# A change to a kernel

A Trainium2 kernel in raw Bass. Each change is traced through the code before it is run; then its result is given, and at the end why.

## The inputs

From the reference program:

~~~python
D_MODEL = 1024
BATCH = 1
SEQ = 512
DEPTH = 1
CHUNK = 64
EPS = 1e-6
RWKV_HEAD = 64
RWKV_HEADS = 8
RWKV_WIDTH = RWKV_HEADS * RWKV_HEAD
DECAY_LORA = 64
ICLR_LORA = 64
GATE_LORA = 128
GN_EPS = 64e-5
MLSTM_HEADS = 4
MLSTM_DK = 64
MLSTM_DV = 128
MLSTM_QK = MLSTM_HEADS * MLSTM_DK
MLSTM_WIDTH = MLSTM_HEADS * MLSTM_DV
CONV_WIDTH = 4
GATE_SOFTCAP = 15.0
MIX_WIDTH = RWKV_WIDTH + MLSTM_WIDTH
RWKV_COLS = 3 * RWKV_WIDTH + DECAY_LORA + ICLR_LORA + GATE_LORA
MLSTM_COLS = 2 * MLSTM_QK + 2 * MLSTM_WIDTH + 2 * MLSTM_HEADS
IN_COLS = RWKV_COLS + MLSTM_COLS
N_GROUPS = 4
EXPERTS_PER_GROUP = 8
N_EXPERTS = N_GROUPS * EXPERTS_PER_GROUP
TOP_K = 2
D_EXPERT = 256
D_CONV = D_MODEL
CONV_WIDTH_2 = 31
SSM_EXPAND = 2
D_INNER = SSM_EXPAND * D_MODEL
HEAD_DIM = 64
N_SSM_HEADS = D_INNER // HEAD_DIM
D_STATE = 128
SSM_CONV_WIDTH = 4
D_XBC = D_INNER + 2 * N_GROUPS * D_STATE
D_FF = ((8 * D_MODEL // 3 + 255) // 256) * 256
NORM_EPS = 1e-6
LN_EPS = 1e-5
def setup_inputs(seed=0):
    out = dict(first_inputs(seed))
    for name, value in second_inputs(seed + 1).items():
        if name != "x":
            out[name + "_2"] = value
    return out
def setup_inputs(seed=0):
    import zlib
    import numpy as np
    out = dict(_drawn_inputs(seed))
    spreads = {}
    factors = {'ada_b': 4.462,
     'mix_norm_w': 7.935,
     'rwkv_w_up': 22.04,
     'rwkv_k_k': 200.0,
     'rwkv_k_a': 4.494,
     'rwkv_gn_w': 64.0,
     'rwkv_gn_b': 200.0,
     'mlstm_conv_b': 200.0,
     'mlstm_i_b': 64.0,
     'mlstm_hn_w': 64.0,
     'ffn_norm_w': 31.816,
     'moe_b_group': 64.0,
     'moe_b_router': 64.0,
     'b_ada_mix_2': 5.571,
     'conv_dw_b_2': 8.0,
     'conv_ln_w_2': 3.976,
     'conv_ln_b_2': 35.732,
     'ssm_conv_b_2': 8.0,
     'd_skip_2': 8.0,
     'ssm_norm_w_2': 3.068,
     'b_ada_ffn_2': 4.781,
     'rwkv_w0': 8.0,
     'mlstm_conv_w': 8.0,
     'mlstm_f_b': 8.0}
    for name, (base, spread) in spreads.items():
        noise = np.random.default_rng([zlib.crc32(name.encode()), seed]).standard_normal(out[name].shape)
        drawn = base * np.exp(spread * noise) if base else spread * noise
        out[name] = __import__('jax').numpy.asarray(drawn.astype(out[name].dtype))
    for name, factor in factors.items():
        out[name] = (out[name] * factor).astype(out[name].dtype)
    return out
~~~

## The kernel

This version passes the check below. Parts that the changes do not touch are left out, as marked.

~~~python
from contextlib import ExitStack
import numpy as np
import concourse.bass as bass
from concourse import mybir
ALU = mybir.AluOpType
ACT = mybir.ActivationFunctionType
F32 = mybir.dt.float32
F32R = mybir.dt.float32r
AX = mybir.AxisListType
P = 128
T = 512
D = 1024
# ... lines 13 to 27 left out
NE = 32
# ... lines 29 to 37 left out
TAPS = 31
UP = 30
COLUMNS = [
# ... lines 41 to 45 left out
    ("mlstm_f_b", 1), ("conv_dw_w_2", TAPS * 8), ("conv_dw_b_2", 8), ("conv_ln_w_2", 8),
# ... lines 47 to 54 left out
CONSTS = [
    ("ident", 128), ("ones", 128), ("head_ones", 128), ("strict64", 64), ("causal64", 64), ("eye64", 64), ("spare", 64),
    ("causal", 128), ("levels", 6 * 128), ("reset64", T), ("reset128", T),
    ("rank_ids", 64), ("rank4", 4), ("rank8", 8), ("half_col", 2), ("slot_values", 16),
]
CON, NCON = {}, 0
# ... lines 61 to 77 left out
GOES_ON = {
# ... lines 79 to 93 left out
    "pair_acs_done": ("moe_w7", 256),
# ... lines 95 to 118 left out
    "later": ("x_landed", 32),
# ... lines 120 to 231 left out
def two_block_program(nc, x_d, w_d, mod_w_d, c_d, col_d, con_d, sma_d, lora_d, combine_d, h_d, y_d, x_kept_d, out_d):
    with ExitStack() as ctx:
        signals = {}
        def S(name):
            while name in GOES_ON:
                name = GOES_ON[name][0]
            if name not in signals:
                signals[name] = ctx.enter_context(nc.semaphore(name))
            return signals[name]
        def at_count(name, n):
            semaphore = S(name)
            while name in GOES_ON:
                name, before = GOES_ON[name]
                n = n + before
            return semaphore, n
# ... lines 247 to 280 left out
        def constant(name, i=0, n=P, rows=P):
            return con[0:rows, CON[name] + i * n:CON[name] + i * n + n]
        def row_to_all(row, rows, lo=0):
            i = CON["ident"] + row
            return con[lo:lo + rows, i:i + 1].broadcast_to([rows, P])
        def row_to_half(row, rows):
            i = CON["ident"] + row
            return con[0:rows, i:i + 1].broadcast_to([rows, 64])
        ident, ones, head_ones = constant("ident"), constant("ones"), constant("head_ones")
# ... lines 290 to 371 left out
        def pe_gate_rows(pe, mm, take):
            out = take(("gate_cols",), ("gate_cols", 5))
            pe.wait_ge(*at_count("m_weights", 3))
            for i, row in enumerate((g_row, k_row)):
                for tt in range(TT):
                    c = (i * TT + tt) * MH
                    mm(out[:, c:c + MH], m_rows(row, tt * P, P), ident[0:MH, 0:MH])
# ... lines 379 to 492 left out
        def dve_q_k(dve):
            dve.wait_ge(*at_count("pads", 1))
            for tap in range(4):
                for t in range(4):
                    src = m_proj[:, t, PAD - 3 + tap:PAD - 3 + tap + T]
                    w = column("mlstm_conv_w", 4 * tap + t)
                    if tap == 0:
                        dve.wait_ge(*at_count("m_proj", t + 1))
                        dve.tensor_scalar(q_k[:, t, :], src, w, None, ALU.mult).then_inc(S("m_conv"), 1)
                    else:
                        dve.wait_ge(*at_count("m_conv", 4 * (tap - 1) + t + 1))
                        dve.scalar_tensor_tensor(q_k[:, t, :], src, w, q_k[:, t, :], ALU.mult, ALU.add).then_inc(S("m_conv"), 1)
        def dve_gate_rows(dve, steps):
            dve.wait_ge(*at_count("forget", 1))
            steps.mark(dve.tensor_tensor_scan(m_rows(b_row), constant("reset128", 0, T, MH), m_rows(f_row), 0.0, ALU.mult, ALU.add))
# ... lines 508 to 530 left out
        def dve_gate_cols(dve):
# ... lines 532 to 554 left out
            for tt in range(TT):
                dve.wait_ge(*at_count("decay", tt + 1))
                dve.tensor_tensor(decay[:, tt, :].rearrange("p (h t) -> p h t", h=MH), decay[:, tt, :].rearrange("p (h t) -> p h t", h=MH),
                                  constant("causal").rearrange("p (a t) -> p a t", a=1).broadcast_to([P, MH, P]), ALU.mult).then_inc(S("decay_masked"), 1)
# ... lines 559 to 632 left out
        def pe_rwkv(pe, mm, flip, take, out_half):
# ... lines 634 to 676 left out
            def level_zero(k):
# ... lines 678 to 680 left out
                def plain(x, q, rows, half, c, i):
                    return mm(out[x][rows, c], ident[rows, half], level_t[rows, q, c])
                def turned(x, q, rows, half, c, i):
                    return mm(out[x][rows, 256 + i * 64:256 + i * 64 + 64], level_t[rows, q, c], ident[rows, half])
# ... lines 685 to 753 left out
            for two in range(2):
                out = [take(("w_t", two, c), ("w_t", 2 * two + c + 1)) for c in range(2)]
                for a in range(2):
                    for i in range(4):
                        for par in range(2):
                            q, h = 4 * two + 2 * a + par, 2 * i + par
# ... lines 760 to 833 left out
        def act_rwkv(act, steps, upper_out):
# ... lines 835 to 896 left out
            for k in range(4):
                act.wait_ge(*at_count("mod_used", MOD_OUT))
                for x, q in enumerate(chains(k)):
                    act.wait_ge(*at_count("u_done", 2 * k + x + 1))
                    act.activation(u_tok[:, q // 2, :].rearrange("p (n two d) -> p n two d", n=4, two=2)[:, :, q % 2, :],
                                   four(bank[at[("u", q)]][:, 0:256]), ACT.Copy).then_inc(S("u"), 1)
            for two in range(2):
                for c in range(2):
                    act.wait_ge(*at_count("w_done", 2 * two + c + 1))
                    into = w_t[:, :, two * 256:two * 256 + 256].rearrange("p n (a c t) -> p n a c t", a=2, c=2)[:, :, :, c, :]
                    act.activation(into, bank[at[("w_t", two, c)]][:, :].rearrange("p (a n t) -> p n a t", a=2, n=4), ACT.Copy).then_inc(S("w_t"), 1)
# ... lines 908 to 956 left out
        def dve_rwkv(dve, steps, modulate, mod_bias, half_add):
# ... lines 958 to 961 left out
            for n in range(RW):
                dve.wait_ge(*at_count("rate", n + 1))
                dve.tensor_tensor_scan(sums[:, n, :], constant("reset64", 0, T), rate[:, n, :], 0.0, ALU.mult, ALU.add).then_inc(S("rate_sums"), 1)
# ... lines 965 to 997 left out
            def masked(kind, q, into, mask):
                out = bank[at[(kind, q)]][:, :].rearrange("p (i h t) -> p i h t", i=2, h=4)
                m = constant(mask, 0, 64).rearrange("p (a t) -> p a t", a=1).broadcast_to([P, 4, 64])
                dve.wait_ge(*at_count("pairs_done", (0 if kind == "ab" else 8) + q + 1))
                if kind == "ab":
                    m = constant(mask, 0, 64).rearrange("p (a t) -> p a t", a=1).broadcast_to([P, 8, 64])
# ... lines 1004 to 1016 left out
            eye = constant("eye64", 0, 64).rearrange("p (a t) -> p a t", a=1).broadcast_to([P, 8, 64])
# ... lines 1018 to 1048 left out
            for c in range(2 * TT):
# ... lines 1050 to 1054 left out
                for par in range(2):
                    by_par = lambda x: x.rearrange("p (n two d) -> p n two d", n=4, two=2)[:, :, par, :]
# ... lines 1057 to 1086 left out
        def pool_rwkv(pool, steps, lower_out):
            for l in range(6):
                for k in range(4):
                    for x, q in enumerate(chains(k)):
# ... lines 1091 to 1096 left out
                        pool.tensor_tensor(four(level_t[:, q, :]), four(ab[:, q, 0:256]),
                                           constant("levels", l, 64).rearrange("p (a t) -> p a t", a=1).broadcast_to([P, 4, 64]), ALU.mult).then_inc(S("level"), 1)
# ... lines 1099 to 1154 left out
        def pe_moe(pe, mm, flip, take, unit, freed):
# ... lines 1156 to 1166 left out
            for tt in range(TT):
                last = mm(out[:, tt * 36:tt * 36 + 36], router_t[0:36, tt * P:tt * P + P], ident[0:36, 0:36], False, True)
# ... lines 1169 to 1173 left out
            mm(out[:, 0:P], constant("causal"), assigned[:, :, :].rearrange("p t e -> p (t e)"), True, False)
            for tt in range(TT):
                later = TT - tt
                last = mm(out[:, P - NE * (later - 1):P + NE].rearrange("p (t e) -> p t e", e=NE), ones,
                          assigned[:, tt:tt + 1, :].broadcast_to([P, later, NE]), False, tt == TT - 1)
# ... lines 1179 to 1203 left out
        def pe_dense(pe, mm, weights):
            pe.wait_ge(*at_count("combine", 1))
            for tt in range(TT):
                last = mm(bank[4][0:NE, tt * P:tt * P + P], combine[:, tt, :], ident)
# ... lines 1208 to 1273 left out
        def dve_moe(dve, steps):
# ... lines 1275 to 1299 left out
            first_max(one_group[:, :, :], gl, gm, constant("rank4", 0, 4), NG)
# ... lines 1301 to 1304 left out
            first_max(first[:, :, :], chosen[:, :, :], m1, constant("rank8", 0, 8), EG)
            step(dve.scalar_tensor_tensor(ranked[:, :, :], first[:, :, :], -3.0e38, chosen[:, :, :], ALU.mult, ALU.add))
            step(dve.tensor_reduce(m2, ranked[:, :, :], AX.X, ALU.max))
            first_max(second[:, :, :], ranked[:, :, :], m2, constant("rank8", 0, 8), EG)
# ... lines 1309 to 1315 left out
            for v in range(2):
                of = constant("slot_values", v, 2 * TT).rearrange("p (t a) -> p t a", a=1).broadcast_to([P, 2 * TT, NE])
# ... lines 1318 to 1323 left out
            dve.tensor_tensor(slot_of[:, :, :], constant("rank_ids", 0, CAP_E).rearrange("p (a n) -> p a n", a=1).broadcast_to([P, 2 * TT, CAP_E]),
# ... lines 1325 to 1569 left out
        later_r = halves("later", "con", CON["strict64"], P)
        ident_r = halves("ident_r", "con", CON["eye64"], P)
        acs_r = halves("acs_r", "con", CON["reset128"], T)
        head_r = halves("head_r", "con", CON["rank_ids"], NE)
        two_heads_r = [halves("two_heads0", "con", CON["head_ones"], P), halves("two_heads1", "sma", T, P)]
        G_UNITS = 14
        X_ORDER = (4, 5, 0, 1, 2, 3)
        DT, DTW, ACS = range(3)
        def ssm_col(which, tt, g):
            c = (which * TT + tt) * NE + SH * g
            return ssm_cols[:, c:c + SH]
        def channel(g, i):
            return 4 * g + i if i < 4 else (16 if i == 4 else 20) + g
        def n_ssm_conv(g, r, tap):
            return 24 * g + 8 * (r // 2) + 2 * tap + r % 2 + 1
        def pe_mix2(pe, mm, flip, take, project, project_both, norm_add, rotation):
            h_tiles = [(mix_h_hi_r[:, k, :], hT_r[:, k, :]) for k in range(KD)]
            def unit_in(g, u):
                if u < 4:
                    i = u // 2
                    if u % 2 == 0:
                        project(("conv_a", g, i), ("conv_y", 2 * (g * TAPS + TAPS - 1) + i + 1), h_tiles, None, None, 6 + i)
                    else:
                        project(("conv_b", g, i), ("conv_gate", 2 * g + i + 1), h_tiles, None, None)
                elif u < 8:
                    project(("z", g, u - 4), ("z", 4 * g + u - 3), h_tiles, None, None)
                else:
                    project(("xbc", g, X_ORDER[u - 8]), ("xbc_raw", 6 * g + u - 7), h_tiles, None, None)
            def group_sum(g):
                out = take(("group_sum", g), ("group_mean", g + 1))
                for j in range(4):
                    pe.wait_ge(*at_count("group_square", 4 * g + j + 1))
                    last = mm(out[:, :], ones, xbc_of[g % 2][:, j, :], j == 0, j == 3)
                last.then_inc(S("group_sum_done"), 1)
            def b_and_c(g):
                b, c = xbc_of[g % 2][:, 4, :], xbc_of[g % 2][:, 5, :]
                out = take(("b_tok", g), ("b_tok", g + 1))
                pe.wait_ge(*at_count("xbc", 6 * g + 1))
                for tt in range(TT):
                    last = flip(out[:, tt * P:tt * P + P], b[:, tt * P:tt * P + P])
                last.then_inc(S("b_turned"), 1)
                out = take(("cb", g), ("cb", g + 1))
                pe.wait_ge(*at_count("xbc", 6 * g + 2))
                for tt in range(TT):
                    last = mm(out[:, tt * P:tt * P + P], b[:, tt * P:tt * P + P], c[:, tt * P:tt * P + P])
                last.then_inc(S("cb_done"), 1)
            def turn_x(g, tt):
                out = take(("x_tok", g, tt), ("x_tok", 7 * g + min(2 * tt + 2, 7)))
                pe.wait_ge(*at_count("xbc", 6 * g + 6))
                for i in range(4):
                    last = flip(out[:, i * P:i * P + P], xbc_of[g % 2][:, i, tt * P:tt * P + P])
                last.then_inc(S("x_turned"), 1)
            def new_state(g, tt):
                out = take(("states", g, tt), ("states", 3 * g + tt + 1))
                pe.wait_ge(*at_count("b_tok", g + 1))
                pe.wait_ge(*at_count("x_tok", 7 * g + 2 * tt + 2))
                mm(out[:, :], b_tok2[:, tt, :], x_w[:, tt % 2, :]).then_inc(S("states_done"), 1)
            def all_acs(g, j):
# ... lines 1628 to 1641 stand in the diff
                for tt in range(1, TT):
                    last = mm(out[:, tt * P:tt * P + P], states[:, tt - 1, j * P:j * P + P], xbc_of[g % 2][:, 5, tt * P:tt * P + P])
                last.then_inc(S("y_off_done"), 1)
            def diag(g, j):
                n = 4 * g + j
                out = take(("y_diag", n), ("y_skip", n + 1))
                pe.wait_ge(*at_count("seg", 2 * n + 2))
                for tt in range(TT):
                    for o in range(2):
                        h = 2 * j + o
                        last = mm(out[64 * o:64 * o + 64, tt * P:tt * P + P], x_dt[:, tt, h * 64:h * 64 + 64], seg[(2 * n + o) % 4][:, tt * P:tt * P + P])
                        if tt == TT - 1:
                            last.then_inc(S("y_diag_done"), 1)
            pe.wait_ge(*at_count("dt_lo", 1))
            out = take(("dt",), ("dt_raw", 1))
            def dt_rows(k):
                hi, lo = h_tiles[k]
                mm(out[0:NE, :], dt_hi_r[:, k, :], hi, k == 0, False)
                mm(out[0:NE, :], dt_lo_r[:, k, :], hi, False, False)
                last = mm(out[0:NE, :], dt_hi_r[:, k, :], lo, False, k == KD - 1)
                if k == KD - 1:
                    last.then_inc(S("dt_done"), 1)
            project_both([(("conv_a", 0, 0), ("conv_y", 2 * (TAPS - 1) + 1), 6), (("conv_b", 0, 0), ("conv_gate", 1), None)],
                         h_tiles, "norm_mix2_h", dt_rows)
            for u in range(2, 8):
                unit_in(0, u)
            out = take(("ssm_cols",), ("ssm_cols", 2))
            pe.wait_ge(*at_count("rows", 2))
            for which, row in ((DT, row_dt), (DTW, row_dtw), (ACS, row_acs)):
                for tt in range(TT):
                    c = (which * TT + tt) * NE
                    mm(out[:, c:c + NE], row[0:NE, tt * P:tt * P + P], ident[0:NE, 0:NE])
            mm(out[:, 3 * P:4 * P], ones[0:NE, :], last_rows[0:NE, :]).then_inc(S("ssm_cols_done"), 1)
            for u in range(8, G_UNITS):
                unit_in(0, u)
            for g in range(NG - 1):
                for u in range(4):
                    unit_in(g + 1, u)
                if g:
                    group_sum(g - 1)
                b_and_c(g)
                turn_x(g, 0)
                for tt in range(TT - 1):
                    unit_in(g + 1, 4 + tt)
                    new_state(g, tt)
                    turn_x(g, tt + 1)
                if g == 0:
                    pe.wait_ge(*at_count("ssm_cols", 2))
                    pe.wait_ge(*at_count("later", 5))
                all_acs(g, 0)
                unit_in(g + 1, 7)
                off(g, 0)
                all_acs(g, 1)
                for j in range(4):
                    unit_in(g + 1, 8 + j)
                    diag(g, j)
                    if j < 3:
                        off(g, j + 1)
                    if j < 2:
                        all_acs(g, j + 2)
                unit_in(g + 1, 12)
                unit_in(g + 1, 13)
            rotation[0] = 8
            g = NG - 1
            conv_tiles = [(conv_hi_r[:, k, :], conv_y_r[:, k, :]) for k in range(KD)]
            def gate_conv(n):
                project(("g_conv", n), ("sig", n + 1), h_tiles, None, None)
            def conv_out(n):
                project(("conv_out", n), ("merge_conv", n + 1), conv_tiles, "conv_lo", list(range(1, KD + 1)) if n == 0 else None)
            gate_conv(0)
            gate_conv(1)
            group_sum(g - 1)
            out = take(("ln_mean",), ("ln_centred", KD))
            pe.wait_ge(*at_count("conv_y", KD * TAPS))
            for k in range(KD):
                last = mm(out[:, :], ones, conv_y[:, k, :], k == 0, k == KD - 1)
            last.then_inc(S("ln_mean_done"), 1)
            gate_conv(2)
            gate_conv(3)
            b_and_c(g)
            turn_x(g, 0)
            gate_conv(4)
            new_state(g, 0)
            turn_x(g, 1)
            out = take(("ln_var",), ("ln_log", 1))
            for k in range(KD):
                pe.wait_ge(*at_count("ln_square", k + 1))
                last = mm(out[:, :], ones, ln_square[:, k, :], k == 0, k == KD - 1)
            last.then_inc(S("ln_var_done"), 1)
            gate_conv(5)
            new_state(g, 1)
            turn_x(g, 2)
            gate_conv(6)
            new_state(g, 2)
            turn_x(g, 3)
            all_acs(g, 0)
            gate_conv(7)
            off(g, 0)
            all_acs(g, 1)
            for j in range(4):
                conv_out(j)
                diag(g, j)
                if j < 3:
# ... lines 1745 to 1763 left out
        def act_mix2(act, steps):
# ... lines 1765 to 1781 left out
                after("z", g, i)
                act.activation(y_ssm[:, 4 * g + i, :], bank[at[("z", g, i)]][:, :], ACT.Silu).then_inc(S("z"), 1)
            def raw_out(g, r):
                i = X_ORDER[r]
                after("xbc", g, i)
                if g:
                    act.wait_ge(*at_count("xbc_conv", n_ssm_conv(g - 1, r, 3)))
                elif r == 0:
                    act.wait_ge(*at_count("pads2", 1))
                act.activation(xbc_raw[:, i, PAD:TP], bank[at[("xbc", g, i)]][:, :], ACT.Copy).then_inc(S("xbc_raw"), 1)
            def xbc_silu(g, *turns):
                for r in turns:
                    i = X_ORDER[r]
                    x = xbc_of[g % 2][:, i, :]
                    act.wait_ge(*at_count("xbc_conv", n_ssm_conv(g, r, 3)))
                    act.activation(x, x, ACT.Silu, bias=column("ssm_conv_b_2", channel(g, i))).then_inc(S("xbc"), 1)
            def squares(g):
                for j in range(4):
                    act.wait_ge(*at_count("y_gated", 4 * g + j + 1))
                    act.activation(xbc_of[g % 2][:, j, :], y_ssm[:, 4 * g + j, :], ACT.Square).then_inc(S("group_square"), 1)
            def mean_out(g):
                act.wait_ge(*at_count("group_sum_done", g + 1))
                if g:
                    act.wait_ge(*at_count("y_ssm", 4 * g))
                act.activation(group_gain, bank[at[("group_sum", g)]][:, :], ACT.Identity, bias=column("eps_norm"), scale=1 / 512).then_inc(S("group_mean"), 1)
            def gain_out(g):
                act.wait_ge(*at_count("group_mean", g + 1))
                steps.mark(act.activation(group_gain, group_gain, ACT.Ln))
                steps.wait()
                act.activation(group_gain, group_gain, ACT.Exp, scale=-0.5).then_inc(S("group_gain"), 1)
            def b_out(g):
                act.wait_ge(*at_count("b_turned", g + 1))
                if g:
                    act.wait_ge(*at_count("states_done", 3 * g))
                act.activation(b_tok2[:, :, :].rearrange("p a b -> p (a b)"), bank[at[("b_tok", g)]][:, :], ACT.Copy).then_inc(S("b_tok"), 1)
            def decays(g, j):
                n = 4 * g + j
                if j == 1 and g < NG - 1:
                    act.wait_ge(*at_count("conv_u", 2 * (g + 1) + 2))
                for o in range(2):
                    m = 2 * n + o
                    act.wait_ge(*at_count("acs_done", m + 1))
                    if m >= 4:
                        act.wait_ge(*at_count("y_diag_done", m - 3))
                    for tt in range(TT):
                        last = act.activation(seg[m % 4][:, tt * P:tt * P + P], bank[at[("acs", m)]][:, tt * P:tt * P + P], ACT.Exp,
                                              bias=ssm_col(ACS, tt, g)[:, m % SH:m % SH + 1], scale=-1.0)
                    last.then_inc(S("seg_exp"), 1)
                act.wait_ge(*at_count("pair_acs_done", n + 1))
                if n >= 2:
                    act.wait_ge(*at_count("y_sum", n - 1))
                act.activation(exp_acs[n % 2], bank[at[("exp_acs", n)]][:, :], ACT.Exp, scale=-1.0).then_inc(S("exp_acs"), 1)
# ... lines 1834 to 1841 stand in the diff
            act.activation(a_pos[0:NE, :], column("a_log_2", 0, NE), ACT.Exp).then_inc(S("a_pos"), 1)
            act.wait_ge(*at_count("dt_done", 1))
            act.wait_ge(*at_count("norm_mix2_h", KD))
            act.activation(row_dt[0:NE, :], bank[at[("dt",)]][0:NE, :], ACT.Identity, bias=column("dt_bias_2", 0, NE)).then_inc(S("dt_raw"), 1)
            act.wait_ge(*at_count("dt_raw", 1))
            act.wait_ge(*at_count("kept_stored", 16))
            steps.mark(act.activation(row_tmp[0:NE, :], row_dt[0:NE, :], ACT.Abs))
            steps.wait()
            steps.mark(act.activation(row_tmp[0:NE, :], row_tmp[0:NE, :], ACT.Exp, scale=-1.0))
            steps.wait()
            act.activation(row_tmp[0:NE, :], row_tmp[0:NE, :], ACT.Ln, bias=column("one", rows=NE)).then_inc(S("dt_log"), 1)
            act.wait_ge(*at_count("later", 3))
            two_heads(0)
            two_heads(1)
            after("conv_a", 0, 0)
            act.wait_ge(*at_count("end_arg", 1))
            act.activation(row_tmp[0:NE, :], row_tmp[0:NE, :], ACT.Exp).then_inc(S("end_exp"), 1)
            gate_b(0, 0)
            after("conv_a", 0, 1)
            gate_b(0, 1)
            for i in range(4):
                z_out(0, i)
            raw_out(0, 0)
            act.wait_ge(*at_count("ssm_cols_done", 1))
            act.wait_ge(*at_count("ssm_cols", 1))
            act.activation(last_exp[:, :], bank[at[("ssm_cols",)]][:, 3 * P:4 * P], ACT.Exp, scale=-1.0).then_inc(S("ssm_cols"), 1)
            for r in range(1, 6):
                raw_out(0, r)
            for g in range(NG - 1):
                if g:
                    squares(g - 1)
                xbc_silu(g, 0, 1)
                after("conv_a", g + 1, 0)
                xbc_silu(g, 2, 3)
                upper_through(at[("unit", "conv_b", g + 1, 0)] + 1)
                xbc_silu(g, 4, 5)
                gate_b(g + 1, 0)
                after("conv_a", g + 1, 1)
                gate_b(g + 1, 1)
                if g:
                    mean_out(g - 1)
                b_out(g)
                for i in range(4):
                    z_out(g + 1, i)
                if g:
                    act.preload_act_table_set(LN_EXP)
                decays(g, 0)
                if g:
                    gain_out(g - 1)
                raw_out(g + 1, 0)
                for j in range(1, 4):
                    decays(g, j)
# ... lines 1894 to 1931 left out
            decays(g, 0)
            gain_out(g - 1)
            after("conv_out", 0)
            for j in range(1, 4):
                decays(g, j)
                after("conv_out", j)
            squares(g)
            after("conv_out", 4)
            mean_out(g)
            gain_out(g)
            after("conv_out", 5)
            act.wait_ge(*at_count("unit_done", at[("unit", "conv_out", KD - 1)]))
            act.wait_ge(*at_count("y_ssm", 16))
            for k in range(16):
                act.activation(ssm_hi_r[:, k, :], y_ssm[:, k, :], ACT.Copy).then_inc(S("ssm_hi"), 1)
            act.wait_ge(*at_count("c_3_landed", 16))
            act.activation(silu_c, silu_c, ACT.Silu).then_inc(S("silu_c"), 1)
            def merged_upper(n):
                act.wait_ge(*at_count("merged", n + 1))
                act.activation(merged_hi_r[:, n, :], merged[n], ACT.Copy).then_inc(S("merged_hi"), 1)
            for n in range(KD):
                act.wait_ge(*at_count("unit_done", at[("unit", "g_ssm", n)]))
                act.wait_ge(*(at_count("merged", n - 1) if n >= 2 else at_count("y_diag_done", SH * NG)))
                act.activation(sig[n % 2], bank[at[("g_ssm", n)]][:, :], ACT.Sigmoid).then_inc(S("sig"), 1)
                if n == KD - 1:
                    act.dma_start(xT[:, :, :].rearrange("p a b -> p (a b)"), x_kept_d[:, 0:KD * T]).then_inc(S("x_back"), 16)
                    act.dma_start(rstd[:, 0, :], x_kept_d[:, KD * T:]).then_inc(S("x_back"), 16)
                if n:
                    merged_upper(n - 1)
            act.preload_act_table_set(LN_EXP)
            merged_upper(KD - 1)
        def dve_mix2(dve, steps, modulate, mod_bias):
            def wide(x, n):
                return x.rearrange("p (h a) -> p h a", a=1).broadcast_to([P, x.shape[1], n])
            def by_head(x):
                return x.rearrange("p (h d) -> p h d", h=SH)
            def gate_u(g):
                for i in range(2):
                    u = bank[at[("conv_a", g, i)]]
                    dve.wait_ge(*at_count("conv_gate", 2 * g + i + 1))
                    dve.wait_ge(*at_count("unit_done", at[("unit", "conv_a", g, i)]))
                    dve.tensor_tensor(u[:, :], conv_sig[:, i, :], u[:, :], ALU.mult).then_inc(S("conv_u"), 1)
            def taps(g, lo, hi):
                for back in range(lo, hi):
                    for i in range(2):
                        k = 2 * g + i
                        u = bank[at[("conv_a", g, i)]]
                        w = column("conv_dw_w_2", 8 * (UP - back) + k)
                        if back == 0:
                            dve.wait_ge(*at_count("conv_u", 2 * g + i + 1))
                            dve.tensor_scalar(conv_y[:, k, :], u[:, :], w, column("conv_dw_b_2", k), ALU.mult, ALU.add).then_inc(S("conv_y"), 1)
# ... lines 1983 to 1989 stand in the diff
                    for r in (2 * two, 2 * two + 1):
                        i = X_ORDER[r]
                        x = xbc_of[g % 2][:, i, :]
                        src = xbc_raw[:, i, PAD - 3 + tap:PAD - 3 + tap + T]
                        w = column("ssm_conv_w_2", 24 * tap + channel(g, i))
                        if tap == 0:
                            dve.wait_ge(*at_count("xbc_raw", 6 * g + r + 1))
                            dve.tensor_scalar(x, src, w, None, ALU.mult).then_inc(S("xbc_conv"), 1)
# ... lines 1998 to 2003 stand in the diff
                                  constant("causal").rearrange("p (a t) -> p a t", a=1).broadcast_to([P, TT, P]), ALU.mult).then_inc(S("cb"), 1)
            def x_out(g, tt):
                dve.wait_ge(*at_count("x_turned", TT * g + tt + 1))
                if g and tt == 0:
                    dve.wait_ge(*at_count("y_diag_done", SH * g))
                src = by_head(bank[at[("x_tok", g, tt)]][:, :])
                dve.tensor_tensor(by_head(x_dt[:, tt, :]), src, wide(ssm_col(DT, tt, g), 64), ALU.mult).then_inc(S("x_tok"), 1)
                if tt == TT - 1:
                    return
                if tt >= 2:
                    dve.wait_ge(*at_count("states_done", 3 * g + tt - 1))
                elif g:
                    dve.wait_ge(*at_count("states_done", 3 * g))
                dve.tensor_tensor(by_head(x_w[:, tt % 2, :]), src, wide(ssm_col(DTW, tt, g), 64), ALU.mult).then_inc(S("x_tok"), 1)
            def state_out(g, tt):
                if tt:
                    dve.wait_ge(*at_count("states", 3 * g + tt))
                    steps.mark(dve.tensor_tensor(by_head(states[:, tt, :]), by_head(states[:, tt - 1, :]),
                                                 wide(last_exp[:, SH * TT * g + tt:SH * TT * (g + 1):TT], 64), ALU.mult))
                    steps.wait()
                dve.wait_ge(*at_count("states_done", 3 * g + tt + 1))
                new = bank[at[("states", g, tt)]][:, :]
                if tt:
                    dve.tensor_tensor(states[:, tt, :], states[:, tt, :], new, ALU.add).then_inc(S("states"), 1)
                else:
                    dve.tensor_copy(states[:, 0, :], new).then_inc(S("states"), 1)
            def weighted(g, j):
                dve.wait_ge(*at_count("cb", g + 1))
                for o in range(2):
                    m = SH * g + 2 * j + o
                    dve.wait_ge(*at_count("seg_exp", m + 1))
                    dve.tensor_tensor(seg[m % 4], seg[m % 4], cb[:, :, :].rearrange("p a b -> p (a b)"), ALU.mult).then_inc(S("seg"), 1)
            def off_out(g, j):
                n = 4 * g + j
                e = exp_acs[n % 2]
                dve.wait_ge(*at_count("exp_acs", n + 1))
                dve.wait_ge(*at_count("y_off_done", n + 1))
                dve.tensor_tensor(e[:, P:T], e[:, P:T], bank[at[("y_off", n)]][:, P:T], ALU.mult).then_inc(S("y_off"), 1)
            def diag_out(g, j):
                n = 4 * g + j
                x, e = xbc_of[g % 2][:, j, :], exp_acs[n % 2]
                dve.wait_ge(*at_count("y_diag_done", 2 * n + 2))
                dve.scalar_tensor_tensor(x, x, column("d_skip_2", n), bank[at[("y_diag", n)]][:, :], ALU.mult, ALU.add).then_inc(S("y_skip"), 1)
                dve.wait_ge(*at_count("y_skip", n + 1))
                dve.wait_ge(*at_count("y_off", n + 1))
                dve.tensor_tensor(x[:, P:T], x[:, P:T], e[:, P:T], ALU.add).then_inc(S("y_sum"), 1)
                dve.wait_ge(*at_count("y_sum", n + 1))
                dve.tensor_tensor(y_ssm[:, n, :], y_ssm[:, n, :], x, ALU.mult).then_inc(S("y_gated"), 1)
            def group_out(g):
                dve.wait_ge(*at_count("group_gain", g + 1))
                for j in range(4):
                    n = 4 * g + j
                    dve.scalar_tensor_tensor(y_ssm[:, n, :], y_ssm[:, n, :], column("ssm_norm_w_2", n), group_gain, ALU.mult, ALU.mult).then_inc(S("y_ssm"), 1)
            def merge_conv(n):
                dve.wait_ge(*at_count("sig", n + 1))
                dve.wait_ge(*at_count("unit_done", at[("unit", "conv_out", n)]))
                dve.tensor_tensor(merged[n], merged[n], bank[at[("conv_out", n)]][:, :], ALU.mult).then_inc(S("merge_conv"), 1)
# ... lines 2061 to 2067 stand in the diff
            steps.wait()
            steps.mark(dve.tensor_scalar(row_tmp[0:NE, :], row_dt[0:NE, :], a_pos[0:NE, :], None, ALU.mult))
            steps.wait()
            steps.mark(dve.tensor_tensor_scan(row_acs[0:NE, :], constant("reset128", 0, T, NE), row_tmp[0:NE, :], 0.0, ALU.mult, ALU.add))
            steps.wait()
            tiles = lambda x: x[0:NE, :].rearrange("h (c t) -> h c t", c=TT)
            last_acs = row_acs[0:NE, P - 1:T:P]
            dve.tensor_tensor(tiles(row_tmp), tiles(row_acs), last_acs.rearrange("h (c t) -> h c t", t=1).broadcast_to([NE, TT, P]),
                              ALU.subtract).then_inc(S("end_arg"), 1)
            dve.tensor_tensor(last_rows[0:NE, :].rearrange("h (a c) -> h a c", c=TT),
                              ident[0:NE, 0:NE].rearrange("h (a c) -> h a c", c=1).broadcast_to([NE, NE, TT]),
                              last_acs.rearrange("h (a c) -> h a c", a=1).broadcast_to([NE, NE, TT]), ALU.mult).then_inc(S("rows"), 1)
            dve.tensor_copy(acs_r[0:NE, :], row_acs[0:NE, :]).then_inc(S("later"), 1)
            dve.wait_ge(*at_count("end_exp", 1))
            dve.tensor_tensor(row_dtw[0:NE, :], row_tmp[0:NE, :], row_dt[0:NE, :], ALU.mult).then_inc(S("rows"), 1)
            dve.wait_ge(*at_count("later", 4))
            dve.tensor_tensor(acs_r[NE:2 * NE, :], row_acs[0:NE, :], acs_r[0:NE, :].bitcast(F32), ALU.subtract).then_inc(S("later"), 1)
            gate_u(0)
# ... lines 2086 to 2094 stand in the diff
                cb_out(g)
                x_out(g, 0)
                taps(g + 1, 0, 3)
                state_out(g, 0)
                x_out(g, 1)
                taps(g + 1, 3, 6)
                state_out(g, 1)
                x_out(g, 2)
                taps(g + 1, 6, 9)
                state_out(g, 2)
                x_out(g, 3)
                taps(g + 1, 9, 12)
                weighted(g, 0)
                off_out(g, 0)
                taps(g + 1, 12, 16)
# ... lines 2110 to 2130 stand in the diff
                dve.scalar_tensor_tensor(conv_y[:, k, :], bank[at[("ln_mean",)]][:, :], -1 / D, conv_y[:, k, :], ALU.mult, ALU.add).then_inc(S("ln_centred"), 1)
            cb_out(g)
            x_out(g, 0)
            state_out(g, 0)
            x_out(g, 1)
            dve.wait_ge(*at_count("ln_std", 1))
            for k in range(KD):
                dve.scalar_tensor_tensor(conv_y[:, k, :], conv_y[:, k, :], column("conv_ln_w_2", k), ln_gain, ALU.mult, ALU.mult).then_inc(S("ln_scaled"), 1)
            state_out(g, 1)
            x_out(g, 2)
            for k in range(KD):
                dve.wait_ge(*at_count("conv_hi", k + 1))
                dve.wait_ge(*at_count("conv_act", k + 1))
                dve.tensor_tensor(conv_y_r[:, k, :], conv_y[:, k, :], conv_hi_r[:, k, :].bitcast(F32), ALU.subtract).then_inc(S("conv_lo"), 1)
            state_out(g, 2)
            x_out(g, 3)
            for j in range(4):
                weighted(g, j)
                off_out(g, j)
                if j == 0:
                    group_out(g - 1)
                merge_conv(j)
                diag_out(g, j)
            merge_conv(4)
            group_out(g)
            for n in range(5, KD):
                merge_conv(n)
            for k in range(16):
                dve.wait_ge(*at_count("ssm_hi", k + 1))
                dve.tensor_tensor(y_ssm_r[:, k, :], y_ssm[:, k, :], ssm_hi_r[:, k, :].bitcast(F32), ALU.subtract).then_inc(S("ssm_lo"), 1)
            def merged_lower(n):
                dve.wait_ge(*at_count("merged_hi", n + 1))
                dve.tensor_tensor(merged_r[n][:, :], merged[n], merged_hi_r[:, n, :].bitcast(F32), ALU.subtract).then_inc(S("merged_lo"), 1)
            for n in range(KD):
                dve.wait_ge(*at_count("sig", KD + n + 1))
                dve.wait_ge(*at_count("unit_done", at[("unit", "ssm_out", n)]))
                dve.tensor_tensor(sig[n % 2], sig[n % 2], bank[at[("ssm_out", n)]][:, :], ALU.mult).then_inc(S("merge_ssm"), 1)
                dve.wait_ge(*at_count("merge_ssm", n + 1))
                dve.wait_ge(*at_count("merge_conv", n + 1))
                dve.tensor_tensor(merged[n], merged[n], sig[n % 2], ALU.add).then_inc(S("merged"), 1)
                if n:
                    merged_lower(n - 1)
                modulate(MOD_OUT + 4 * n, MOD_OUT + 4 * n + 4)
            merged_lower(KD - 1)
            mod_bias(MOD_OUT, MODS)
            dve.wait_ge(*at_count("x_back", 32))
            for k in range(KD):
                dve.scalar_tensor_tensor(xT[:, k, :], xT[:, k, :], column("final_norm_w", k), rstd[:, 0, :], ALU.mult, ALU.mult).then_inc(S("kept"), 1)
            dve.wait_ge(*at_count("mod", 5))
            dve.wait_ge(*at_count("kept", KD))
            for n in range(KD):
                dve.wait_ge(*at_count("unit_done", at[("unit", "w_out2", n)]))
# ... lines 2183 to 2303 left out
        def pool_split(pool, first, count, before, homes=2):
# ... lines 2305 to 2325 left out
        def _(pe):
# ... lines 2327 to 2330 left out
            def mm(out, lhsT, rhs, start=True, stop=True):
                return pe.matmul(out, lhsT, rhs, start=start, stop=stop, skip_group_check=True)
            def flip(out, x):
                return pe.matmul(out, x, ident, start=True, stop=True, is_transpose=True, skip_group_check=True)
# ... lines 2335 to 2913 left out
def const_array():
# ... lines 2915 to 2919 left out
    put("ident", s == t)
# ... lines 2921 to 2932 left out
    put("reset128", np.broadcast_to(tok % 128 != 0, (P, T)))
# ... lines 2934 to 2978 left out
~~~

## The check

Each version is built for the chip and then run in the instruction-level simulator with its race detector on. The run must end, and the outputs must be finite and agree with the reference within bounds. A version can fail by a data race, a semaphore race, a deadlock, NaN or inf, wrong values, a read of memory that it has not written, or a refusal by the build. The simulator fills memory that was never written with NaN and refuses most reads of bytes that still belong to an earlier tile.

## Change 1, to the kernel above

~~~diff
--- before.py
+++ after.py
@@ -1628,14 +1628,14 @@
                 for o in range(2):
                     h, m = SH * g + 2 * j + o, SH * g + 2 * j + o
                     out = take(("acs", m), ("seg_exp", m + 1))
-                    mm(out[:, :], head_r[0:2 * NE, h:h + 1].broadcast_to([2 * NE, P]), acs_r[0:2 * NE, :], True, False)
+                    mm(out[:, :], head_r[:, h:h + 1].broadcast_to([P, P]), acs_r[:, :], True, False)
                     mm(out[:, :].rearrange("p (c t) -> p c t", c=TT), ident_r[:, :],
                        later_r[:, :].rearrange("p (a t) -> p a t", a=1).broadcast_to([P, TT, P]), False, True).then_inc(S("acs_done"), 1)
             def off(g, j):
                 n = 4 * g + j
                 out = take(("exp_acs", n), ("exp_acs", n + 1))
                 pe.wait_ge(*at_count("two_heads", n + 1))
-                mm(out[:, :], two_heads_r[n % 2][0:2 * NE, :], acs_r[0:2 * NE, :]).then_inc(S("pair_acs_done"), 1)
+                mm(out[:, :], two_heads_r[n % 2][:, :], acs_r[:, :]).then_inc(S("pair_acs_done"), 1)
                 out = take(("y_off", n), ("y_off", n + 1))
                 if j == 0:
                     pe.wait_ge(*at_count("states", 3 * g + 3))
@@ -1834,8 +1834,8 @@
                 if n + 2 < 4 * NG:
                     two_heads(n + 2)
             def two_heads(n):
-                act.activation(two_heads_r[n % 2][0:2 * NE, :].rearrange("p (o a) -> p o a", o=2),
-                               head_r[0:2 * NE, 2 * n:2 * n + 2].bitcast(F32).rearrange("p (o a) -> p o a", a=1).broadcast_to([2 * NE, 2, 64]),
+                act.activation(two_heads_r[n % 2][:, :].rearrange("p (o a) -> p o a", o=2),
+                               head_r[:, 2 * n:2 * n + 2].bitcast(F32).rearrange("p (o a) -> p o a", a=1).broadcast_to([P, 2, 64]),
                                ACT.Copy).then_inc(S("two_heads"), 1)
             upper_through(first + 1)
             act.wait_ge(*at_count("x_moe", KD))
@@ -1983,7 +1983,7 @@
                         else:
                             dve.wait_ge(*at_count("conv_y", 2 * (g * TAPS + back - 1) + i + 1))
                             dve.scalar_tensor_tensor(conv_y[:, k, back:T], u[:, 0:T - back], w, conv_y[:, k, back:T], ALU.mult, ALU.add).then_inc(S("conv_y"), 1)
-            def ssm_conv(g, two):
+            def ssm_conv(g, two, back):
                 if g >= 2 and two == 0:
                     dve.wait_ge(*at_count("group_sum_done", g - 1))
                 for tap in range(4):
@@ -1998,6 +1998,7 @@
                         else:
                             dve.wait_ge(*at_count("xbc_conv", n_ssm_conv(g, r, tap - 1)))
                             dve.scalar_tensor_tensor(x, src, w, x, ALU.mult, ALU.add).then_inc(S("xbc_conv"), 1)
+                    taps(g, back + tap, min(back + tap + 1, TAPS))
             def cb_out(g):
                 dve.wait_ge(*at_count("cb_done", g + 1))
                 dve.tensor_tensor(cb[:, :, :], bank[at[("cb", g)]][:, :].rearrange("p (c t) -> p c t", c=TT),
@@ -2061,7 +2062,7 @@
             dve.memset(xbc_raw[:, :, 0:PAD], 0.0).then_inc(S("pads2"), 1)
             dve.tensor_scalar(later_r[:, :], constant("causal"), -LATER, LATER, ALU.mult, ALU.add).then_inc(S("later"), 1)
             dve.tensor_copy(ident_r[:, :], ident).then_inc(S("later"), 1)
-            dve.tensor_tensor(head_r[0:2 * NE, :], ident[0:2 * NE, 0:NE], ident[0:2 * NE, NE:2 * NE], ALU.add).then_inc(S("later"), 1)
+            dve.tensor_tensor(head_r[:, :], ident[:, 0:NE], ident[:, NE:2 * NE], ALU.add).then_inc(S("later"), 1)
             dve.wait_ge(*at_count("a_pos", 1))
             dve.wait_ge(*at_count("dt_log", 1))
             steps.mark(dve.scalar_tensor_tensor(row_dt[0:NE, :], row_dt[0:NE, :], 0.0, row_tmp[0:NE, :], ALU.max, ALU.add))
@@ -2086,9 +2087,9 @@
             taps(0, 0, 16)
             dve.wait_ge(*at_count("ssm_cols_done", 1))
             dve.tensor_copy(ssm_cols[:, :], bank[at[("ssm_cols",)]][:, 0:3 * P]).then_inc(S("ssm_cols"), 1)
-            taps(0, 16, TAPS)
+            taps(0, 16, 20)
             for two in range(3):
-                ssm_conv(0, two)
+                ssm_conv(0, two, 20 + 4 * two)
             dve.wait_ge(*at_count("ssm_cols", 2))
             for g in range(NG - 1):
                 gate_u(g + 1)
@@ -2110,21 +2111,20 @@
                 weighted(g, 1)
                 diag_out(g, 0)
                 off_out(g, 1)
-                taps(g + 1, 16, 20)
+                taps(g + 1, 16, 19)
                 weighted(g, 2)
                 diag_out(g, 1)
                 off_out(g, 2)
-                taps(g + 1, 20, 23)
+                ssm_conv(g + 1, 0, 19)
                 weighted(g, 3)
                 diag_out(g, 2)
                 off_out(g, 3)
                 if g:
                     group_out(g - 1)
-                taps(g + 1, 23, 26)
+                taps(g + 1, 23, 24)
                 diag_out(g, 3)
-                taps(g + 1, 26, TAPS)
-                for two in range(3):
-                    ssm_conv(g + 1, two)
+                ssm_conv(g + 1, 1, 24)
+                ssm_conv(g + 1, 2, 28)
             g = NG - 1
             dve.wait_ge(*at_count("ln_mean_done", 1))
             for k in range(KD):
~~~

### Trace

1. The hunks in diff order.
 - `all_acs`: stationary becomes `head_r[:, h:h + 1]` broadcast to [128, 128], moving `acs_r[:, :]`. K goes from 64 to 128.
 - `off`: `two_heads_r[n % 2][:, :]` against `acs_r[:, :]`, K=128.
 - `two_heads`: ACT writes and reads 128 partitions instead of 64.
 - `ssm_conv`: gains `back`; after each tap it issues one step of `taps`.
 - `head_r` is written over 128 partitions.
 - The opening: `taps(0, 16, 20)`, then three `ssm_conv(0, two, 20 + 4 * two)`.
 - The loop body: tap ranges are recut; `ssm_conv(g + 1, 0, 19)` moves ahead of `weighted(g, 3)`, the others follow `diag_out(g, 3)`.

2. What is in rows 64 to 127 of `acs_r`? The view is `halves("acs_r", "con", CON["reset128"], T)`. DVE writes rows 0:32 (`tensor_copy`) and 32:64 (`subtract`) only. The upper rows keep the constant at that place, and `put("reset128", np.broadcast_to(tok % 128 != 0, (P, T)))` fills all 128 rows with 0 or 1. So the bytes are written and finite, on the printed lines. The loading DMA and the body of `halves` are left out.

3. What multiplies those rows? `head_r = ident[:, 0:NE] + ident[:, NE:2 * NE]`. Row 70 has its one in column 70, outside both slices, so rows 64 to 127 are 0+0. Row 5 has a one in column 5, and row 37 likewise in column 5. The extra products are 0·0 or 0·1, so the PSUM sum is unchanged. Values 0 and 1 lose nothing in a reduced fp32 format. The same holds for `two_heads_r`, a copy of two `head_r` columns over 128 rows: upper rows zero.

4. Are the wider operands legal and ordered? K=128, M=128, N=512 fits the array and one bank. The DVE inputs of `head_r` both start at partition 0, so the Trainium skill's quadrant-hang condition does not apply. `two_heads(0)` follows `act.wait_ge(*at_count("later", 3))`, and `head_r` is the third `later` increment. PE waits `later` 5 before the first `all_acs`, covering both halves of `acs_r`. No `later` increment was added or removed. Whether a builder check tracks the rounding of fp32r bytes is not on the printed lines.

5. Do the newly overwritten rows destroy something still read? `head_r` replaces 32 columns of `rank_ids` on rows 64:128. Its printed reader, `dve_moe`, reads all partitions and is earlier DVE work. `two_heads_r[0]` replaces `head_ones`, and `two_heads_r[1]` a stretch of `sma` at column T. Rows 0:64 of all of these were already destroyed at the same moment. A reader using only rows 64:128 of `sma` is not visible, and none is assumed.

6. Does every tap run once? For group 0: 0-15, 16-19, then calls with `back` 20, 24, 28. The last call gives 28, 29, 30, and at tap 3 `taps(0, 31, min(32, 31))`, an empty range. That is 31 taps. For later groups: 0-15 in pieces, 16-18, 19-22, 23, 24-27, then 28-30 and an empty one. Again 31, in rising order. Thus `conv_y` increments keep their sequence, and step back=20, i=0, k=0 still waits for 2·19+1=39, which is the same channel's back=19 product. The last one waits 2·29+i+1.

7. Do `xbc_conv` counts survive? `n_ssm_conv` is 24g+8(r//2)+2·tap+r%2+1. Order within a call remains tap then r; the interposed taps increment only `conv_y`. For g=1, two=0, tap 0 brings 25 and 26, tap 1 waits 25 and 26. The calls run two=0, 1, 2, so counts agree.

8. Can the earlier `ssm_conv(g + 1, 0, 19)` overwrite live data? It writes `xbc_of[(g+1)%2][:, 4 and 5]`, while group g uses the other parity. Prior owner is group g-1. For g+1=2 the call waits `group_sum_done` 1, which is `group_sum(0)`. PE issues that after all `off(0, j)` and `diag(0, j)`, and the Trainium skill states that matmuls complete in program order, so reads of planes 4 and 5 are over. Planes 0 to 3 are read last by `group_sum` itself, covered by the same wait. For g+1=1 parity 1 is first used. For g+1=3 the wait is 2, produced in PE trip 2.

9. Does that early call close a cycle? It needs `xbc_raw` 6(g+1)+1 and +2. `raw_out(g+1, 0)` stands after `decays(g, 0)`. The place of `raw_out(g+1, 1)` is left out. Its PE unit, `unit_in(g+1, 9)`, precedes `diag(g, 1)` and follows `diag(g, 0)`, which needs `seg` from `weighted(g, 0)`. If ACT issues it after `decays(g, 1)` or `decays(g, 2)`, the DVE inputs required are `weighted(g, 0)`, `diag_out(g, 0)` and `off_out(g, 1)` at most; all are ahead of the moved call.

10. The worse placing, after `decays(g, 3)`, needs `off(g, 3)` on PE, hence `diag(g, 2)` and `weighted(g, 2)`, and `y_sum` of `diag_out(g, 1)`; these also precede the call on DVE. Bank release for `off(g, 3)` asks `off_out(g, 2)` at latest under a six-bank rotation, again ahead. Nothing required lies in `weighted(g, 3)`, `diag_out(g, 2)` or `off_out(g, 3)`.

11. Does delaying the last tap block PE? `unit_in(g+1, 0)` takes the conv_a bank, freed by `conv_y` 2·(31g+30)+1. For g=0 that is 61, issued inside `ssm_conv(0, 2)`, which needs `xbc_raw` 5 and 6. PE issues `unit_in(0, 12)` and `(0, 13)` before `unit_in(1, 0)`, and ACT issues `raw_out(0, 5)` before its loop. In the middle trip, units 12 and 13 of group g+1 likewise close PE trip g. ACT's next trip shows no `raw_out` before `xbc_silu(g, 4, 5)`, so raw turns 4 and 5 belong to the preceding trip. No ring forms.

12. The tail: group 3 taps end with `ssm_conv(3, 2, 28)`; `ln_mean` waits `conv_y` 8·31=248, and 4·62=248 are issued before DVE waits for `ln_mean_done`. `group_sum(2)` needs `y_gated` 12, from `diag_out(2, 3)`, issued ahead of the remaining convolutions. ACT lines there are left out; DVE's order of prerequisites holds.

13. Weighing: no certain fault emerged. The riskiest new access is PE reading `acs_r` rows 64:128, closed by the full-height `reset128` constant and the zero upper rows of `head_r`. The next is the moved `ssm_conv`, closed by `group_sum_done` and by prerequisites that all precede it. Remaining doubt lies in the hidden `halves`, the `sma` layout and builder checks on fp32r. The forecast is a pass.

Verdict before the run: it passes the check (chance of passing: 80 in 100).

### Result

The version read memory that it had not written, or went out of bounds.

~~~text
RuntimeError: Attempt to read data for sbuf tensor acs_r_82 (id: 55) accessed memory that's potentially conflicting with
  - con (line 250, 
~~~

## Trying a fix

The message names a read through `acs_r_82` (id 55) of bytes that may still belong to `con`; line 250 goes with `con`, and the text is cut after it. `acs_r` is laid over the constant at `CON["reset128"]`. DVE writes it in rows 0:32 and 32:64 only, so rows 64:128 still hold what was written through `con`. The change's `acs_r[:, :]` in `all_acs`, and again in `off`, reads them. That `reset128` is finite there does not make these bytes belong to `acs_r`. The repair must write rows 64:128 through `acs_r` after the `reset128` scan and before `later` 4 and 5. One zero fill serves both matmuls and keeps K=128. `head_r` and `two_heads_r` are already written over 128 rows.

~~~diff
--- before.py
+++ after.py
@@ -2079,4 +2079,5 @@
                               ident[0:NE, 0:NE].rearrange("h (a c) -> h a c", c=1).broadcast_to([NE, NE, TT]),
                               last_acs.rearrange("h (a c) -> h a c", a=1).broadcast_to([NE, NE, TT]), ALU.mult).then_inc(S("rows"), 1)
+            dve.tensor_copy(acs_r[2 * NE:P, :], ident[2 * NE:P, 0:1].broadcast_to([P - 2 * NE, T]))
             dve.tensor_copy(acs_r[0:NE, :], row_acs[0:NE, :]).then_inc(S("later"), 1)
             dve.wait_ge(*at_count("end_exp", 1))
~~~

Column 0 of `ident` is zero in rows 64:128, so the fill gives `acs_r` its own finite rows with no new count. DVE completes in order, and the next `tensor_copy` raises `later` to 4; PE waits for 5. `decays` likewise covers four writes with one increment on the last. The risks are a detector that wants an increment on the fill itself, and a hidden reader of the upper `sma` rows or an ordering fault in the recut taps. A pass is likely. Chance of passing: 80 in 100.

The patched version passed the check.

The run confirms that rows 64:128 needed a write as `acs_r`; it did not run on a chip. The patch quiets the check: each product there was already zero. It gives up nothing of the change and adds one DVE write. "after the `reset128` scan and before `later` 4 and 5" is too strict: the scan reads rows 0:NE, and PE waits only for 5. The upper `sma` rows were guessed at.

## Why change 1 failed

The deciding rule is the check's own: it "refuses most reads of bytes that still belong to an earlier tile". Before the change, `acs_r[0:2 * NE, :]` kept both matmuls inside the rows that DVE had written as `acs_r`.

The printed code points to a checker-only fault: the stale bytes are 0 or 1 from `put("reset128", ...)`, and rows 64 to 127 of `head_r` and `two_heads_r` are 0, so each extra product is 0. On a chip: not run.

The trace in hindsight. Step 2 went wrong. It established exactly the failing fact, "The upper rows keep the constant at that place", then settled on "the bytes are written and finite". That answers the NaN rule only. The question to ask was whether rows 64 to 127 had a writer under the new name, and the two writes that the step itself lists answer it with no.

Step 3's arithmetic is right, but it shows the sum is harmless, which the ownership rule does not consider. Step 13 named this read as the riskiest access and closed it with the constant, the very owner the message objects to.

Step 9's "at most" is false for `decays(g, 2)`: it waits for `off(g, 2)`, which PE issues after `diag(g, 1)`, and that needs `weighted(g, 1)`. That call also precedes the moved one, so the conclusion stands. Step 10's "six-bank rotation" is not a printed number; the code prints only `rotation[0] = 8` and banks `6 + i` for conv_a. The recounted values 31, 39, 61, 25, 26 and 248 hold. The patched version kept the recut taps and the moved `ssm_conv` and passed, so no second fault showed.

To carry over. When a matmul operand is widened over more partitions of a tensor that aliases an older one, check that every added row was written under the new tensor's name; finite leftovers and zero weights make the sum right but do not satisfy a checker that tracks which tensor owns the bytes.
